# A change to a kernel

A Trainium2 kernel in raw Bass. Each change is traced through the code before it is run; then its result is given, and at the end why.

## The inputs

From the reference program:

~~~python
D_MODEL = 1024
BATCH = 1
SEQ = 1024
DEPTH = 1
DEC_BATCH = 8
DEC_SEQ = 4
PAST_LEN = 8192
PAGE_SIZE = 128
CONV_WIDTH = D_MODEL
CONV_K = 3
GDN_HEADS = 8
GDN_DK = 128
GDN_DV = 128
GDN_CONV_K = 4
GDN_CHUNK = 64
GDN_QK = GDN_HEADS * GDN_DK
GDN_V = GDN_HEADS * GDN_DV
GDN_CONV_CH = 2 * GDN_QK + GDN_V
MEM_TOKENS = 256
MEM_HEADS = 4
MEM_HEAD_DIM = D_MODEL // MEM_HEADS
MEM_Q = MEM_HEADS * MEM_HEAD_DIM
PEER_HEADS = 8
PEER_N_KEYS = 128
PEER_N_EXPERTS = PEER_N_KEYS * PEER_N_KEYS
PEER_D_KEY = 256
PEER_D_HALF = PEER_D_KEY // 2
PEER_TOPK = 16
PEER_BLOCK = 256
N_BRANCHES = 3
EPS = 1e-6
SPLITS = (CONV_WIDTH, CONV_WIDTH, CONV_WIDTH,
          GDN_QK, GDN_QK, GDN_V, GDN_V, GDN_HEADS, GDN_HEADS,
          MEM_Q, N_BRANCHES * D_MODEL)
IN_COLS = 3 * CONV_WIDTH + 2 * GDN_QK + 2 * GDN_V + 2 * GDN_HEADS + MEM_Q + N_BRANCHES * D_MODEL
kernel_name = 'hybrid_conv_gdn_mem_peer_step'
~~~

The reference program's inputs, by name, type and shape:

~~~text
x_prompt: float32 [1, 1024, 1024]
x_sample: float32 [8, 4, 1024]
mem_prompt: float32 [1, 256, 1024]
cache_mem_k: float32 [1, 8, 256, 4, 256]
cache_mem_v: float32 [1, 8, 256, 4, 256]
state_conv: float32 [1, 8, 2, 1024]
state_gdn_conv: float32 [1, 8, 3, 3072]
state_gdn: float32 [1, 8, 8, 128, 128]
norm_mix_g: float32 [1, 1024]
w_in: float32 [1, 1024, 11280]
conv_w: float32 [1, 3, 1024]
gdn_conv_w: float32 [1, 4, 3072]
gdn_a_log: float32 [1, 8]
gdn_dt_bias: float32 [1, 8]
gdn_norm_g: float32 [1, 128]
mem_norm_g: float32 [1, 1024]
w_mem_kv: float32 [1, 1024, 2048]
w_br_conv: float32 [1, 1024, 1024]
w_br_gdn: float32 [1, 1024, 1024]
w_br_mem: float32 [1, 1024, 1024]
w_out: float32 [1, 1024, 1024]
norm_ffn_g: float32 [1, 1024]
peer_w_q: float32 [1, 1024, 2048]
peer_sub_keys: float32 [1, 2, 8, 128, 128]
peer_u: float32 [1, 16384, 1024]
peer_v: float32 [1, 16384, 1024]
final_norm_g: float32 [1024]
~~~

## The kernel

This version passes the check below. Parts that the changes do not touch are left out, as marked.

~~~python
from contextlib import ExitStack
import concourse.bass as bass
from concourse import mybir
P = 128
F32 = mybir.dt.float32
F32R = mybir.dt.float32r
I32 = mybir.dt.int32
U32 = mybir.dt.uint32
ALU = mybir.AluOpType
ACT = mybir.ActivationFunctionType
X = mybir.AxisListType.X
ds = bass.ds
D = 1024
KT = D // P
TP = 1024
NB, TS = 8, 4
NS = NB * TS
N = TP + NS
NCH = 3
CH = N // NCH
NT = 9
CK, GK = 3, 4
H = 8
M = 256
MT = M // P
MH = 4
TOPK = 16
# ... lines 28 to 33 left out
A_GAIN = A_TAP + CK
A_ROWS = A_GAIN + 4
MIX, FFN, FINAL, MEM = range(4)
G_TAP = NB * (GK - 1)
G_ROWS = G_TAP + GK
A_OUT = (NB + 1) * (CK - 1)
G_OUT = (NB + 1) * (GK - 1)
def chunk(c):
    return slice(c * CH, (c + 1) * CH)
class Weights:
    def __init__(self, nc, ctx, name, slots_of=None):
        def sem(n):
            return nc.alloc_semaphore(f"{name}_{n}")
# ... lines 47 to 57 left out
        self.high = [ctx.enter_context(nc.sbuf_tensor(f"{name}_high{s}", [P, KT, P], F32R)) for s in range(2)]
        self.low = [ctx.enter_context(nc.sbuf_tensor(f"{name}_low{s}", [P, KT, P], F32R)) for s in range(2)]
def load_weights(sp, wt, dram, column, w, s, first=False):
# ... lines 61 to 65 left out
def cut_weights(pool, wt, s, turn, w, first=False):
# ... lines 67 to 74 left out
def multiply(pe, wt, high, low, banks, s, rows=P, cut=None):
# ... lines 76 to 86 left out
    def __init__(self, eng, sem, base=0):
        self.eng, self.sem, self.base, self.n = eng, sem, base, 0
# ... lines 89 to 110 left out
        def sb(name, shape):
            return ctx.enter_context(nc.sbuf_tensor("su_" + name, shape, F32))
        def sem(name):
            return nc.alloc_semaphore("su_" + name)
# ... lines 115 to 120 left out
        sq = sb("sq", [P, 3, CH])
        root, rinv = sb("root", [P, CH]), sb("rinv", [P, CH])
        full = sb("full", [P, 4, CH])
        ps_t = ctx.enter_context(nc.psum_tensor("su_t", [P, 3, 512], F32))
# ... lines 125 to 130 left out
        turned, mem_kept, x_kept, x_saved = sem("turned"), sem("mem_kept"), sem("x_kept"), sem("x_saved")
        squared, summed, rooted, inverted = sem("squared"), sem("summed"), sem("rooted"), sem("inverted")
# ... lines 133 to 135 left out
        block = ctx.enter_context(nc.Block())
# ... lines 137 to 224 left out
            def turn(kind, t):
                arrive(kind, t)
                size = P if kind == "mem" else x_size[t]
                for half in range(2):
                    q = 2 * t + half + (0 if kind == "mem" else 2 * MT)
                    bank_free(q)
                    for c in range(4):
                        at = (4 * half + c) * P
                        last = pe.transpose(ps_t[:, q % 3, c * P:c * P + size], slot(kind, t)[0:size, at:at + P],
                                            k["ident"][0:size, 0:size])
                    last.then_inc(turned, 1)
# ... lines 236 to 456 left out
    starts, total = {}, 0
    for name, tiles, _ in RUNS:
# ... lines 459 to 463 left out
        def sb(name, shape, dt=F32):
            return ctx.enter_context(nc.sbuf_tensor(name, shape, dt))
        def sem(name):
            return nc.alloc_semaphore(name)
        ps = ctx.enter_context(nc.psum_tensor("p_in", [P, 2, 4, 512], F32))
# ... lines 469 to 485 left out
        stored = [sem("stored0"), sem("stored1")]
# ... lines 487 to 489 left out
        block = ctx.enter_context(nc.Block())
# ... lines 491 to 506 left out
        def _(pool):
            with pool.Fori(1, total // 2) as i:
                for u in range(2):
                    cut_weights(pool, wt, u, i, 2 * i + u)
# ... lines 511 to 692 left out
SCALE = (D // MH) ** -0.5
# ... lines 694 to 698 left out
        def sb(name, shape, dt=F32):
            return ctx.enter_context(nc.sbuf_tensor(name, shape, dt))
        def sem(name):
            return nc.alloc_semaphore("ap_" + name)
        q = sb("ap_q", [P, 2, KT, P])
        probs = sb("ap_probs", [P, 2, MH, M])
        top, bias, total, inv = (sb("ap_" + n, [P, 2, MH]) for n in ("top", "bias", "total", "inv"))
# ... lines 706 to 708 left out
        ps_t = ctx.enter_context(nc.psum_tensor("ap_t", [P, MH * MT, P], F32))
        ps_o = ctx.enter_context(nc.psum_tensor("ap_o_ps", [P, KT, P], F32))
        landed = [sem("landed0"), sem("landed1")]
        stored = [sem("stored0"), sem("stored1")]
        scored, topped, biased, raised, own, normed, turned, kept, summed, out_kept = (
            sem(n) for n in ("scored", "topped", "biased", "raised", "own", "normed", "turned", "kept", "summed", "out_kept"))
        block = ctx.enter_context(nc.Block())
        @block.sync
        def _(sp):
            def load(t, s, first=False):
                if not first:
                    sp.wait_ge(scored, t - 1)
                sp.dma_start(q[:, s, :, :], tmp["mq"][:, :, ds(t * P, P)]).then_inc(landed[s], 16)
            for s in range(2):
                load(s, s, first=True)
            for b in range(NB):
                load_cache(sp, io, cache, cache_in, "cache_mem_k", b)
            with sp.Fori(1, tiles // 2) as i:
                for s in range(2):
                    load(2 * i + s, s)
        @block.gpsimd
        def _(pool):
            with pool.Fori(0, tiles // 2) as i:
                for s in range(2):
                    pool.wait_ge(out_kept, 2 * i + s + 1)
                    pool.dma_start(tmp["ym"][:, :, ds((2 * i + s) * P, P)], o[:, s, :, :]).then_inc(stored[s], 16)
            for s in range(2):
                pool.wait_ge(stored[s], 16 * (tiles // 2))
# ... lines 737 to 748 left out
            def values(i, s):
                t = 2 * i + s
                pe.wait_ge(normed, t + 1)
                for b in range(MH * MT):
                    last = pe.transpose(ps_t[:, b, :], probs[:, s, b // MT, (b % MT) * P:(b % MT + 1) * P], k["ident"][:, :])
                last.then_inc(turned, 1)
                pe.wait_ge(kept, t + 1)
                for c in range(KT):
                    for m in range(MT):
                        last = pe.matmul(ps_o[:, c, :], v_rows[:, m, c * P:(c + 1) * P], pT[:, s, (c // 2) * MT + m, :],
                                         start=(m == 0), stop=(m == MT - 1))
                last.then_inc(summed, 1)
# ... lines 761 to 807 left out
            def turn(i, kind=None):
                for s in range(2):
                    t = 2 * i + s
                    dve.wait_ge(scored, t + 1)
                    dve.reduce_max(top[:, s, :], ps_s[:, :, :], X).then_inc(topped, 1)
                    norm(t, s)
                    if s == 1:
                        outputs(i, t - 1, 0, first=(kind == "first"))
                    elif kind != "first":
                        outputs(i - 1, t - 1, 1, first=(kind == "second"))
# ... lines 818 to 822 left out
def attend_samples(nc, k, io, tmp, cache, cache_in):
    R = MH * TS
    with ExitStack() as ctx:
        def sb(name, shape, dt=F32):
            return ctx.enter_context(nc.sbuf_tensor(name, shape, dt))
        def sem(name):
            return nc.alloc_semaphore("as_" + name)
# ... lines 830 to 833 left out
        top, bias, total, inv = (sb("as_" + n, [P, 1]) for n in ("top", "bias", "total", "inv"))
        pT = sb("as_pT", [P, MT, P])
        o = sb("as_o", [P, KT, NS])
        ps_t = ctx.enter_context(nc.psum_tensor("as_t", [P, 4, 4, P], F32))
        ps_s = ctx.enter_context(nc.psum_tensor("as_s", [P, 512], F32))
        ps_o = ctx.enter_context(nc.psum_tensor("as_o_ps", [P, KT, NS], F32))
        q_in, zeroed, padded, turned, kept, kept_act, scored, summed, out_kept, stored = (
            sem(n) for n in ("q_in", "zeroed", "padded", "turned", "kept", "kept_act", "scored", "summed", "out_kept", "stored"))
        soft = sem("soft")
        block = ctx.enter_context(nc.Block())
        @block.sync
        def _(sp):
            sp.dma_start(q[:, :, :], tmp["mq"][:, :, TP:N]).then_inc(q_in, 16)
            for b in range(NB):
                sp.wait_ge(turned, 4 * (b + 1))
                load_cache(sp, io, cache, cache_in, "cache_mem_v", b)
            sp.wait_ge(out_kept, 1)
            sp.dma_start(tmp["ym"][:, :, TP:N], o[:, :, :]).then_inc(stored, 16)
            sp.wait_ge(stored, 16)
# ... lines 853 to 879 left out
        def _(act):
            for g in range(0, 4 * NB, 2):
                act.wait_ge(turned, g + 1)
                if g >= 8:
                    act.wait_ge(scored, g // 4 - 1)
                act.copy(kT[:, (g // 4) % 2, 4 * (g % 2):4 * (g % 2) + 4, (g // 2 % 2) * P:(g // 2 % 2 + 1) * P],
                         ps_t[:, g % 4, :, :]).then_inc(kept_act, 1)
            act.wait_ge(soft, 1)
            act.mul(bias[:, :], top[:, :], -SCALE).then_inc(soft, 1)
            act.wait_ge(soft, 2)
            act.activation(probs[:, :], ps_s[:, 0:M], ACT.Exp, bias=bias[:, 0:1], scale=SCALE,
                           accum_out=total[:, 0:1]).then_inc(soft, 1)
        @block.tensor
        def _(pe):
            def turn(b):
                pe.wait_ge(cache_in[b], 16)
                for g in range(4 * b, 4 * b + 4):
                    if g >= 4:
                        pe.wait_ge(kept if g % 2 else kept_act, (g - 4) // 2 + 1)
                    for c in range(4):
                        at = (4 * (g % 2) + c) * P
                        last = pe.transpose(ps_t[:, g % 4, c, :], cache[:, b, g // 2 % 2, at:at + P], k["ident"][:, :])
                    last.then_inc(turned, 1)
# ... lines 903 to 928 left out
HG = H // 2
# ... lines 930 to 932 left out
def over_columns(values, columns=P):
    return values.unsqueeze(2).broadcast_to([values.shape[0], values.shape[1], columns])
def decay_sums(nc, k):
    with ExitStack() as ctx:
        def sem(name):
            return nc.alloc_semaphore("sums_" + name)
        ps = ctx.enter_context(nc.psum_tensor("sums_ps", [P, 3, NT * H], F32))
        summed, masked, done = sem("summed"), sem("masked"), sem("done")
        block = ctx.enter_context(nc.Block())
        @block.tensor
        def _(pe):
            for n, mask in enumerate(("upto", "after", "ones")):
                last = pe.matmul(ps[:, n, :], k[mask][:, :], k["glog"][:, :, :], start=True, stop=True)
            last.then_inc(summed, 1)
        @block.scalar
        def _(act):
            act.wait_ge(summed, 1)
            act.activation(k["decays"][:, :, :, :], ps[:, :, :], ACT.Exp).then_inc(done, 1)
        @block.vector
        def _(dve):
            dve.wait_ge(done, 1)
            dve.tensor_tensor(k["beta_decay"][:, :, :], k["beta"][:, :, :], k["decays"][:, 0, :, :], ALU.mult)
# ... lines 955 to 967 left out
def delta_prompt(nc, k, io, tmp, S_seq, S_seq_in):
    chunks = TP // P
    NL = len(LEVELS)
    with ExitStack() as ctx:
        def sb(name, dt=F32):
            return [ctx.enter_context(nc.sbuf_tensor(f"dp_{name}{g}", [P, HG, P], dt)) for g in range(2)]
        def sem(name):
            return nc.alloc_semaphore("dp_" + name)
# ... lines 976 to 987 left out
        banks = ctx.enter_context(nc.psum_tensor("dp_ps", [P, 2, 4, HG, P], F32))
        landed = [sem("landed0"), sem("landed1")]
        stored = [sem("stored0"), sem("stored1")]
# ... lines 991 to 995 left out
        block = ctx.enter_context(nc.Block())
# ... lines 997 to 1043 left out
            def turn(out, src):
                for h in range(HG):
                    last = pe.transpose(out[:, h, :], src[:, h, :], k["ident"][:, :])
                return last
# ... lines 1048 to 1143 left out
        def _(act):
# ... lines 1145 to 1151 left out
            def root(n, g, summed, rooted, out):
# ... lines 1153 to 1214 left out
                    own.did(pool.tensor_tensor(weight[g][:, :, :], over_heads(k["after"][:, :]), over_columns(beta), ALU.mult))
# ... lines 1216 to 1235 left out
        def _(dve):
# ... lines 1237 to 1267 left out
            def chunk_turn(i, s, kind=None):
# ... lines 1269 to 1283 left out
                    dve.tensor_tensor(inv[g][:, :, :], over_heads(k["ident"][:, :]), Lm[g][:, 0, :, :], ALU.subtract)
                    dve.wait_ge(m["turned1"], n + 1)
                    dve.tensor_tensor(invT[g][:, :, :], over_heads(k["ident"][:, :]), B(g, 2), ALU.subtract).then_inc(m["inv_ready"], 1)
# ... lines 1287 to 1289 left out
                for lv in range(1, NL):
                    for g in range(2):
                        n = 2 * t + g
                        dve.wait_ge(m["grown"], level_at(t, lv - 1, g, NL - 1))
                        if lv < NL - 1:
                            at = blocks_of(inv[g], lv, 0)
                            dve.tensor_tensor(at, at, packed(B(g, 0), lv), ALU.subtract)
                        at = blocks_of(invT[g], lv, 1)
# ... lines 1298 to 1342 left out
def delta_samples(nc, k, io, tmp, S, S_in):
    levels = [s for s in LEVELS if s < TS]
    last_tile = NT - 1
    with ExitStack() as ctx:
        def sb(name, shape, dt=F32):
            return ctx.enter_context(nc.sbuf_tensor("ds_" + name, shape, dt))
        def sem(name):
            return nc.alloc_semaphore("ds_" + name)
        qkv = sb("qkv", [P, 3, H, NS])
        z = sb("z", [P, H, NS])
        upto, after = sb("upto", [NS, NS]), sb("after", [NS, NS])
        sq, root, rinv = sb("sq", [P, 2, H, NS]), sb("root", [P, 2, H, NS]), sb("rinv", [P, 2, H, NS])
# ... lines 1355 to 1358 left out
        sums, beta_decay = sb("sums", [NS, 2, H]), sb("beta_decay", [NS, H])
# ... lines 1360 to 1370 left out
        ps = ctx.enter_context(nc.psum_tensor("ds_ps", [P, 8, 512], F32))
        landed, made, did_pe, did_act, stored, S_step = (
# ... lines 1373 to 1376 left out
        block = ctx.enter_context(nc.Block())
        def cols(b, rows=P, n=NS):
            return ps[0:rows, b, 0:H * n].rearrange("p (h n) -> p h n", n=n)
        def wide(b, rows=NS):
# ... lines 1381 to 1383 left out
        def _(sp):
            sp.dma_start(qkv[:, :, :, :], tmp["qkv"][:, :, TP:N].rearrange("p (a h) n -> p a h n", h=H)).then_inc(landed, 16)
            sp.dma_start(z[:, :, :], tmp["z"][:, :, TP:N]).then_inc(landed, 16)
            sp.wait_ge(made, 21)
            sp.dma_start(tmp["yb"][:, :, TP:N], y[:, :, :]).then_inc(stored, 16)
            for h in range(H):
                sp.wait_ge(S_step, 2 * h + 2)
                sp.dma_start(io["out_gdn_s"][:, h].rearrange("b d e -> d b e"), S[:, :, h, :]).then_inc(stored, 16)
            sp.wait_ge(stored, 16 * (H + 1))
# ... lines 1393 to 1410 left out
            own.did(dve.tensor_tensor(after[:, :], k["after"][0:NS, 0:NS], k["same_seq"][:, :], ALU.mult))
# ... lines 1412 to 1434 left out
            dve.tensor_tensor(inv[:, :, :], over_heads(k["ident"][0:NS, 0:NS], H), Lm[:, 0, :, :], ALU.subtract)
            dve.wait_ge(did_pe, 4)
            own.did(dve.tensor_tensor(invT[:, :, :], over_heads(k["ident"][0:NS, 0:NS], H), cols(6, NS), ALU.subtract))
# ... lines 1438 to 1502 left out
            def turn(out, src, n):
                for h in range(H):
                    last = pe.transpose(out[:, h, :], src[:, h, :], k["ident"][0:n, 0:n])
                return last
# ... lines 1507 to 1551 left out
def multiply_by_rows(pe, wt, high, low, banks, s, cut=None, row_done=None):
# ... lines 1553 to 1564 left out
def merge_branches(nc, k, io, tmp, x2T, high, low, wt, wt_next, gain):
    stages = (("ya", "w_br_conv"), ("yb", "w_br_gdn"), ("ym", "w_br_mem"))
    W0 = 3 * KT
    units = NCH * KT
    with ExitStack() as ctx:
        def sb(name, shape, dt=F32):
            return ctx.enter_context(nc.sbuf_tensor("mb_" + name, shape, dt))
        def sem(name):
            return nc.alloc_semaphore("mb_" + name)
        ps = ctx.enter_context(nc.psum_tensor("mb_ps", [P, 2, 4, 512], F32))
        raw = sb("raw", [P, KT, N])
        gate = sb("gate", [P, 2, N])
# ... lines 1577 to 1581 left out
        root, rinv = gate[:, 0, chunk(0)], gate[:, 0, chunk(1)]
        sq = [gate[:, 1, chunk(n)] for n in range(NCH)]
# ... lines 1584 to 1591 left out
        squared, summed, rooted, inverted, normed, h_high_made, h_low_made, x2_out = (
            sem(n) for n in ("squared", "summed", "rooted", "inverted", "normed", "h_high_made", "h_low_made", "x2_out"))
        block = ctx.enter_context(nc.Block())
# ... lines 1595 to 1647 left out
        def _(pe):
# ... lines 1649 to 1672 left out
            def rows(u, kks, cut=False):
# ... lines 1674 to 1775 left out
        def _(dve):
# ... lines 1777 to 1781 left out
            def weigh(st, i, s):
# ... lines 1783 to 1786 left out
                for n in range(NCH):
                    at = merged[:, ds(c, 1), chunk(n)].rearrange("p o n -> p (o n)") if st == 0 else part[:, s, chunk(n)]
# ... lines 1789 to 1793 left out
            def weigh_last():
# ... lines 1795 to 1797 left out
                for n in range(NCH):
                    dve.tensor_tensor(part[:, 1, chunk(n)], ps[:, 1, n, 0:CH], gate[:, 1, chunk(n)], ALU.mult).then_inc(weighed, 1)
                    dve.wait_ge(weighed, n + 1)
                    at = merged[:, KT - 1, chunk(n)]
# ... lines 1802 to 1810 left out
            def scale(n, cs):
# ... lines 1812 to 1857 left out
ROUTE_TILES = 2 * H + 4
SPREAD_TILES = 44
STASHED = ROUTE_TILES + SPREAD_TILES
# ... lines 1861 to 1864 left out
class Acts:
    def __init__(self, nc, ctx):
        def sb(name, shape, dt=F32):
            return ctx.enter_context(nc.sbuf_tensor("ea_" + name, shape, dt))
        def sem(name):
            return nc.alloc_semaphore("ea_" + name)
        self.u_raw = sb("u_raw", [P, 2, D])
        self.uT_high = [sb(f"uT_high{s}", [P, KT, P], F32R) for s in range(2)]
        self.uT_low = [sb(f"uT_low{s}", [P, KT, P], F32R) for s in range(2)]
        self.coef = sb("coef", [P, 2, N])
        self.ps_t = ctx.enter_context(nc.psum_tensor("ea_t", [P, 2, 4, P], F32))
        self.banks = ctx.enter_context(nc.psum_tensor("ea_banks", [P, NCH, 512], F32))
        self.u_in = [sem("u_in0"), sem("u_in1")]
        self.u_turned, self.uT_high_made, self.uT_low_made = sem("u_turned"), sem("uT_high_made"), sem("uT_low_made")
        self.chunk_done, self.chunk_kept = sem("chunk_done"), sem("chunk_kept")
        self.stored = [sem("stored0"), sem("stored1")]
def load_u(eng, acts, io, e, s):
    eng.dma_start(acts.u_raw[:, s, :], io["peer_u"][ds(e * P, P), :]).then_inc(acts.u_in[s], 16)
def turn_u(pe, k, acts, half, s, first=False):
# ... lines 1884 to 1888 left out
        last = pe.transpose(acts.ps_t[:, c // 4, c % 4, :], acts.u_raw[:, s, c * P:(c + 1) * P], k["ident"][:, :])
# ... lines 1890 to 1900 left out
def raise_u(act, acts, io, e, s, before, more=True):
# ... lines 1902 to 1907 left out
        last = act.copy(acts.uT_high[s][:, 4 * b:4 * b + 4, :], acts.ps_t[:, b, :, :])
    last.then_inc(acts.uT_high_made, 1)
def gelu_chunk(act, acts, tmp, half, s, n, q, first=False):
# ... lines 1911 to 1914 left out
    if n == NCH - 1:
        act.wait_ge(acts.chunk_kept, q + 1)
        act.dma_start(tmp["acts"][ds(2 * half + s, 1), :, :].rearrange("o p n -> p (o n)"), acts.coef[:, s, :]).then_inc(acts.stored[s], 16)
def cut_u(dve, acts, e, s):
    dve.wait_ge(acts.uT_high_made, e + 1)
    for b in range(2):
        last = dve.tensor_tensor(acts.uT_low[s][:, 4 * b:4 * b + 4, :], acts.ps_t[:, b, :, :],
                                 acts.uT_high[s][:, 4 * b:4 * b + 4, :].bitcast(F32), ALU.subtract)
    last.then_inc(acts.uT_low_made, 1)
def acts_end(e):
    return 6 * e + 6 if e < 2 * H else 12 * H + 3 * (e - 2 * H) + 3
def top_experts(nc, k, io, tmp, high, low, room, picks, wt, acts):
# ... lines 1927 to 1929 left out
    with ExitStack() as ctx:
        def sb(name, shape, dt=F32):
            return ctx.enter_context(nc.sbuf_tensor("tk_" + name, shape, dt))
        def sem(name):
            return nc.alloc_semaphore("tk_" + name)
        ps = ctx.enter_context(nc.psum_tensor("tk_ps", [P, 3, 512], F32))
# ... lines 1936 to 1941 left out
        rows = free[:, 3 * NT * P:6 * NT * P].rearrange("q (t n c) -> q t n c", t=NT, n=3)
        cand = free[:, 6 * NT * P:6 * NT * P + NT * PAIRS].rearrange("q (t c) -> q t c", t=NT)
        top = [sb(f"top{s}", [P, NT, TOPK]) for s in range(2)]
        at = [sb(f"at{s}", [P, NT, TOPK], U32) for s in range(2)]
        keys_in = [sem("keys_in0"), sem("keys_in1")]
        turned, keysT_kept, padded = sem("turned"), sem("keysT_kept"), sem("padded")
# ... lines 1948 to 1950 left out
        sums = sb("sums", [P, NT, TOPK])
# ... lines 1952 to 1957 left out
        shifted, total, inv = sb("shifted", [P, NT, TOPK]), sb("total", [P, NT]), sb("inv", [P, NT])
# ... lines 1959 to 1961 left out
        block = ctx.enter_context(nc.Block())
        @block.sync
        def _(sp):
            for s in range(2):
                load_u(sp, acts, io, s, s)
            for w in range(tiles):
                if w >= 2:
                    sp.wait_ge(turned, w - 1)
                sp.dma_start(keys[:, w % 2, :], io["peer_sub_keys"][w % 2, w // 2]).then_inc(keys_in[w % 2], 16)
            with sp.Fori(1, tiles // 2) as i:
                for u in range(2):
                    load_weights(sp, wt, io["peer_w_q"], (2 * i + u) * P, 2 * i + u, u)
# ... lines 1974 to 1989 left out
        def _(pool):
            for s in range(2):
                pool.memset(qT[s][:, N:NT * P], 0.0).then_inc(padded, 1)
            cut_queries(pool, 1, 0)
            with pool.Fori(1, H - 1) as i:
                cut_queries(pool, i, 1)
                cut_queries(pool, i + 1, 0)
                pick_keys(pool, i - 1)
            cut_queries(pool, H - 1, 1)
            pick_keys(pool, H - 2)
            pick_keys(pool, H - 1)
# ... lines 2001 to 2003 left out
        def _(pe):
            def product(i, u, first=False):
                w, q = 2 * i + u, 12 * i + 6 * u
                pe.wait_ge(wt.low_made, w + 1)
                for n in range(NCH):
                    if not first:
                        pe.wait_ge(acts.chunk_kept, q + n - 2)
# ... lines 2011 to 2016 left out
            def scores(i, u, first=False):
                w = 2 * i + u
                pe.wait_ge(acts.chunk_kept, 12 * i + 6 * u + 3)
# ... lines 2020 to 2032 left out
            for w in range(tiles):
# ... lines 2034 to 2036 left out
                pe.transpose(ps[:, w % 2, 0:P], keys[:, w % 2, :], k["ident"][:, :]).then_inc(turned, 1)
# ... lines 2038 to 2064 left out
        def _(act):
# ... lines 2066 to 2072 left out
            def keep_q(i, u):
                for n in range(NCH):
                    act.wait_ge(acts.chunk_done, 12 * i + 6 * u + n + 1)
                    act.copy(qT[u][:, chunk(n)], acts.banks[:, n, 0:CH]).then_inc(acts.chunk_kept, 1)
# ... lines 2077 to 2116 left out
        def _(dve):
            cut_u(dve, acts, 0, 0)
            for w in range(tiles):
                dve.wait_ge(turned, w + 1)
# ... lines 2121 to 2150 left out
            def select(h, own):
                for a0, a1, nb, at0 in ((0, TOP_A, TOPK, 0), (TOP_A, TOPK, TOP_B, WIDE)):
                    one = top[0][:, :, a0:a1].unsqueeze(3).broadcast_to([P, NT, a1 - a0, nb])
                    two = top[1][:, :, 0:nb].unsqueeze(2).broadcast_to([P, NT, a1 - a0, nb])
                    pairs = cand[:, :, at0:at0 + (a1 - a0) * nb].rearrange("p t (a b) -> p t a b", b=nb)
# ... lines 2156 to 2175 left out
                dve.tensor_tensor(shifted[:, :, :], sums[:, :, :], over_columns(sums[:, :, 0], TOPK), ALU.subtract).then_inc(shifted_done, 1)
# ... lines 2177 to 2244 left out
def spread_gates(nc, k, io, tmp, high, low, room, picks, wt, acts):
    UN = 4
    BT = GATE_BLOCK
    blocks = N // BT
    units = 2 * BT // UN
    per_tile = units // 4
    SLOTS = 3
    with ExitStack() as ctx:
        def sb(name, shape, dt=F32):
            return ctx.enter_context(nc.sbuf_tensor("sg_" + name, shape, dt))
        def sem(name):
            return nc.alloc_semaphore("sg_" + name)
# ... lines 2257 to 2263 left out
        ps = ctx.enter_context(nc.psum_tensor("sg_ps", [P, SLOTS, UN, P], F32))
        cut, now_made, hot_made, spread, kept = (sem(n) for n in ("cut", "now_made", "hot_made", "spread", "kept"))
        stored = [sem("stored0"), sem("stored1")]
# ... lines 2267 to 2272 left out
        def _(dve):
# ... lines 2274 to 2277 left out
            def round_of(i, first=False):
                if not first:
                    dve.wait_ge(hot_made, units * i)
                dve.tensor_copy(now, chosen[:, :, ds(i * 2 * BT, 2 * BT)]).then_inc(now_made, 1)
                dve.wait_ge(now_made, i + 1)
                for r in range(units):
                    s = r % SLOTS
                    if not (first and r < SLOTS):
                        dve.wait_ge(spread, units * i + r - (SLOTS - 1))
                    for u in range(UN):
                        at = r * UN + u
# ... lines 2289 to 2301 left out
        def _(pe):
            def unit(i, r, first=False):
                s = r % SLOTS
                pe.wait_ge(hot_made, units * i + r + 1)
                if not (first and r < SLOTS):
                    pe.wait_ge(kept, units * i + r - (SLOTS - 1))
# ... lines 2308 to 2325 left out
        def _(act):
            def keep(i, r):
                act.wait_ge(spread, units * i + r + 1)
                at = r * UN % BT
                act.copy(out[r * UN // BT][:, :, at:at + UN], ps[:, r % SLOTS, :, :].rearrange("p n i -> p i n")).then_inc(kept, 1)
            def round_of(i, first=False):
                for r in range(units):
                    if r * UN % BT == 0 and not first:
                        act.wait_ge(stored[r * UN // BT], 16 * i)
# ... lines 2335 to 2345 left out
            for s in range(2):
                act.wait_ge(acts.stored[s], 16 * (STASHED // 2))
        @block.sync
        def _(sp):
            with sp.Fori(0, rounds) as i:
                for bs in range(2):
                    sp.wait_ge(kept, units * i + (bs + 1) * units // 2)
                    sp.dma_start(tmp["gates"][ds(2 * i + bs, 1), :, :, :].rearrange("o j i n -> j (o i) n"), out[bs]).then_inc(stored[bs], 16)
            for bs in range(2):
                sp.wait_ge(stored[bs], 16 * rounds)
def experts(nc, k, io, tmp, high, low, yT, acts, wt):
    pairs = STASHED // 2
    assert 2 * STASHED == NE // P
    units = KT * NCH
    STASH, LIVE = 0, 1
    with ExitStack() as ctx:
        def sb(name, shape, dt=F32):
            return ctx.enter_context(nc.sbuf_tensor("ex_" + name, shape, dt))
        def sem(name):
            return nc.alloc_semaphore("ex_" + name)
        gate = sb("gate", [P, 2, N])
        kept = sb("kept", [P, N])
        c_high = [[sb(f"c_high{a}{s}", [P, N], F32R) for s in range(2)] for a in range(2)]
        c_low = [[sb(f"c_low{a}{s}", [P, N], F32R) for s in range(2)] for a in range(2)]
        v_raw = wt.raw
        ps_y = ctx.enter_context(nc.psum_tensor("ex_y", [P, 3, 512], F32))
# ... lines 2372 to 2378 stand in the diff
            return 2 * g + s + (STASHED if kind == LIVE else 0)
        def first_chunk(g, s):
            return 3 * (STASHED + 2 * g + s) + 48
        @block.sync
        def _(sp):
            def load_gate(kind, g, s, slot, first=False):
                j = turn_of(kind, g, s)
                if not first:
                    sp.wait_ge(coef_low, j - 1)
                sp.dma_start(gate[:, slot, :].rearrange("p (b n) -> p b n", n=GATE_BLOCK),
                             tmp["gates"][:, :, ds(tile_of(kind, g, s), 1), :].rearrange("b j o n -> j b (o n)")).then_inc(gate_in[slot], 16)
            def load_kept(g, s, weighed_before=None):
                if weighed_before is not None:
                    sp.wait_ge(weighed, weighed_before)
                sp.dma_start(kept[:, :], tmp["acts"][ds(2 * g + s, 1), :, :].rearrange("o p n -> p (o n)")).then_inc(kept_in, 16)
            def load_v(kind, g, m):
                for s in range(2):
                    if m is not None:
                        sp.wait_ge(v_low_made, 2 * m + s - 1)
                    sp.dma_start(v_raw[:, s, :, :].rearrange("p c d -> p (c d)"),
                                 io["peer_v"][ds(tile_of(kind, g, s) * P, P), :]).then_inc(v_in[s], 16)
# ... lines 2400 to 2404 left out
            for c in range(KT):
                sp.dma_start(yT[:, c, :], tmp["x2T"][:, c, :]).then_inc(x2_in, 16)
            load_gate(LIVE, 0, 0, 0)
            def turn(g):
                load_gate(LIVE, g - 1, 1, 1)
                load_v(LIVE, g - 1, 2 * g - 1)
                load_gate(STASH, g, 0, 0)
                load_kept(g, 0, turn_of(STASH, g, 0) - 2)
                load_gate(STASH, g, 1, 1)
                load_v(STASH, g, 2 * g)
                load_kept(g, 1, turn_of(STASH, g, 0) + 1)
                load_gate(LIVE, g, 0, 0)
# ... lines 2417 to 2430 stand in the diff
                    c, n = q // NCH, q % NCH
# ... lines 2432 to 2442 stand in the diff
                products(g, 0)
                values(LIVE, 2 * g - 1, 4 * g)
                if not last:
                    turn_u(pe, k, acts, half + 1, 0)
                products(g, 1)
                values(STASH, 2 * g, 4 * g + 2)
            half = STASHED // 2
            turn_u(pe, k, acts, half, 1)
            products(0, 0)
            turn_u(pe, k, acts, half + 1, 0)
            products(0, 1)
            values(STASH, 0, 2, first=True)
# ... lines 2455 to 2461 stand in the diff
                for s in range(2):
                    act.wait_ge(v_in[s], 16 * m + 16)
                    if before is not None:
                        act.wait_ge(multiplied, before)
                    act.copy(v_high[s][:, :, :], v_raw[:, s, :, :]).then_inc(v_high_made, 1)
            def raise_coef(kind, g, s, slot):
                j = turn_of(kind, g, s)
                act.wait_ge(weighed, j + 1)
                act.copy(c_high[kind][s][:, :], gate[:, slot, :]).then_inc(coef_high, 1)
            def gelu(g, s, first=False):
                q = first_chunk(g, s)
                for n in range(NCH):
                    act.wait_ge(acts.chunk_done, q + n + 1)
                    if n == 0 and not first:
                        act.wait_ge(weighed, turn_of(LIVE, g - 1, s) + 1)
                    act.activation(acts.coef[:, s, chunk(n)], acts.banks[:, n, 0:CH], ACT.Gelu).then_inc(acts.chunk_kept, 1)
# ... lines 2478 to 2491 left out
                gelu(g, 1)
            raise_next(0, 1)
            raise_coef(STASH, 0, 0, 0)
            raise_v(0)
            gelu(0, 0, first=True)
            raise_coef(STASH, 0, 1, 1)
            raise_next(1, 0)
            raise_coef(LIVE, 0, 0, 0)
            gelu(0, 1, first=True)
            with act.Fori(1, pairs - 2) as g:
                turn(g)
            turn(pairs - 2, left=1)
# ... lines 2504 to 2510 stand in the diff
                dve.wait_ge(gate_in[slot], 16 * nth + 16)
                if kind == LIVE:
                    dve.wait_ge(acts.chunk_kept, first_chunk(g, s) + NCH)
                    coef = acts.coef[:, s, :]
                else:
                    dve.wait_ge(kept_in, 16 * (2 * g + s) + 16)
                    coef = kept[:, :]
                dve.tensor_tensor(gate[:, slot, :], gate[:, slot, :], coef, ALU.mult).then_inc(weighed, 1)
            def cut_coef(kind, g, s, slot):
                j = turn_of(kind, g, s)
                dve.wait_ge(coef_high, j + 1)
                dve.tensor_tensor(c_low[kind][s][:, :], gate[:, slot, :], c_high[kind][s][:, :].bitcast(F32), ALU.subtract).then_inc(coef_low, 1)
            def cut_v(m, s, v_high=wt.high, v_low=wt.low):
                dve.wait_ge(v_high_made, 2 * m + s + 1)
                dve.tensor_tensor(v_low[s][:, :, :], v_raw[:, s, :, :], v_high[s][:, :, :].bitcast(F32), ALU.subtract).then_inc(v_low_made, 1)
            def sum_up(m, a=0, b=units):
                for q in range(a, b):
                    c, n = q // NCH, q % NCH
                    dve.wait_ge(multiplied, m * units + q + 1)
                    at = yT[:, c, chunk(n)]
                    dve.tensor_tensor(at, at, ps_y[:, n, 0:CH], ALU.add).then_inc(summed, 1)
# ... lines 2532 to 2561 left out
            sum_up(0)
            with dve.Fori(1, pairs - 1) as g:
                turn(g)
            g = pairs - 1
            turn(g, last=True)
            m = 2 * g
            sum_up(m, 0, 6)
            weigh(LIVE, g, 1, 1, 2 * g + 1)
            sum_up(m, 6, 12)
            cut_coef(LIVE, g, 1, 1)
            sum_up(m, 12, 16)
            cut_v(m + 1, 0, acts.uT_high, acts.uT_low)
# ... lines 2574 to 2656 stand in the diff
    norm_mix_g=(1, D), w_in=(D, COL_GATE + 3 * D), conv_w=(CK, D), gdn_conv_w=(GK, 3 * D),
    gdn_a_log=(H,), gdn_dt_bias=(H,), gdn_norm_g=(P,), mem_norm_g=(1, D), w_mem_kv=(D, 2 * D),
    w_br_conv=(D, D), w_br_gdn=(D, D), w_br_mem=(D, D), w_out=(D, D), norm_ffn_g=(1, D),
    peer_w_q=(D, 2 * D), peer_sub_keys=(2, H, P, P), peer_u=(NE, D), peer_v=(NE, D), final_norm_g=(1, D))
OUTS = dict(
    out_y=(N, D), out_mem_k=(M, D), out_mem_v=(M, D), out_conv_p=(CK - 1, D), out_gconv_p=(GK - 1, 3 * D),
    out_gdn_p=(H, P, P), out_conv_s=(NB * (CK - 1), D), out_gconv_s=(NB * (GK - 1), 3 * D),
    out_gdn_s=(NB, H, P, P))
def build(nc, io):
    tmp = {name: nc.dram_tensor("tmp_" + name, shape, F32, kind="Internal").ap()
           for name, shape in dict(
               xT=(P, KT, N), ya=(P, KT, N), qkv=(P, 3 * KT, N), z=(P, KT, N), mq=(P, KT, N), gate=(P, 3 * KT, N),
               ym=(P, KT, N), yb=(P, KT, N), x2T=(P, KT, N), gates=(N // GATE_BLOCK, P, P, GATE_BLOCK),
               acts=(STASHED, P, N)).items()}
    with ExitStack() as ctx:
        def sb(name, shape, dt=F32):
            return ctx.enter_context(nc.sbuf_tensor(name, shape, dt))
# ... lines 2674 to 2678 left out
        def gain(n):
            return k["chan_a"][:, :, A_GAIN + n:A_GAIN + n + 1]
        with ExitStack() as memory:
            kT = memory.enter_context(nc.sbuf_tensor("kT", [P, KT, M], F32))
            v_rows = memory.enter_context(nc.sbuf_tensor("v_rows", [P, MT, D], F32))
            with nc.cleanup_on_exit(), ExitStack() as part:
# ... lines 2685 to 2689 left out
                with nc.sbuf_tensor("xT", [P, KT, N], F32) as xT, nc.sbuf_tensor("w_ab", [P, KT, 2 * H], F32) as w_ab:
                    start_up(nc, k, io, tmp, xT, high, low, wt, w_ab, w_ab_high, w_ab_low, kT, v_rows)
                project_in(nc, k, io, tmp, high, low, wt, w_ab_high, w_ab_low)
            with nc.cleanup_on_exit(), ExitStack() as part:
                cache = part.enter_context(nc.sbuf_tensor("cache", [P, NB, MT, D], F32))
                cache_in = [nc.alloc_semaphore(f"cache_in{b}") for b in range(NB)]
                attend_prompt(nc, k, io, tmp, kT, v_rows, cache, cache_in)
                attend_samples(nc, k, io, tmp, cache, cache_in)
        with nc.cleanup_on_exit(), ExitStack() as part:
# ... lines 2699 to 2702 left out
            S_seq_in = nc.alloc_semaphore("S_seq_in")
            delta_prompt(nc, k, io, tmp, S_seq, S_seq_in)
            delta_samples(nc, k, io, tmp, S_seq, S_seq_in)
        with nc.cleanup_on_exit(), nc.sbuf_tensor("yT", [P, KT, N], F32) as yT:
            with ExitStack() as part:
                high = part.enter_context(nc.sbuf_tensor("h2_high", [P, KT, N], F32R))
                low = part.enter_context(nc.sbuf_tensor("h2_low", [P, KT, N], F32R))
                with nc.cleanup_on_exit(), ExitStack() as streams:
                    wt_merge = Weights(nc, streams, "w_mb")
                    wt_keys = Weights(nc, streams, "w_tk", slots_of=wt_merge)
                    merge_branches(nc, k, io, tmp, yT, high, low, wt_merge, wt_keys, gain(FFN))
                    acts = Acts(nc, streams)
                    with nc.sbuf_tensor("picks", [P, 2 * NT * TOPK * TOPK], F32) as picks:
# ... lines 2716 to 2722 stand in the diff
    from concourse.bass_utils import run_bass_kernel_spmd as _run
    nc = _bacc.Bacc("TRN2", target_bir_lowering=False, num_devices=1)
    tokens = [_np.reshape(inputs[name], (-1, D)) for name in ("x_prompt", "x_sample")]
    named = dict(inputs, x=_np.concatenate(tokens), mem=inputs["mem_prompt"])
    io, arrays = {}, {}
    for name, shape in SHAPES.items():
        arrays["in_" + name] = _np.ascontiguousarray(_np.reshape(named[name], shape))
        io[name] = nc.dram_tensor("in_" + name, shape, F32, kind="ExternalInput").ap()
    for name, shape in OUTS.items():
        io[name] = nc.dram_tensor(name, shape, F32, kind="ExternalOutput").ap()
    build(nc, io)
    r = _run(nc, [arrays], core_ids=[0]).results[0]
# ... lines 2735 to 2739 left out
~~~

## The check

Each version is built for the chip and then run in the instruction-level simulator with its race detector on. The run must end, and the outputs must be finite and agree with the reference within bounds. A version can fail by a data race, a semaphore race, a deadlock, NaN or inf, wrong values, a read of memory that it has not written, or a refusal by the build. The simulator fills memory that was never written with NaN and refuses most reads of bytes that still belong to an earlier tile.

## Change 1, to the kernel above

~~~diff
--- before.py
+++ after.py
@@ -2372,7 +2372,20 @@
         x2_in, kept_in, weighed, coef_high, coef_low, v_high_made, v_low_made, multiplied, summed = (
             sem(n) for n in ("x2_in", "kept_in", "weighed", "coef_high", "coef_low", "v_high_made", "v_low_made", "multiplied", "summed"))
         gate_in, v_in = ([sem(f"{n}{s}") for s in range(2)] for n in ("gate_in", "v_in"))
+        out_total, out_root, out_rinv = (sb(n, [P, NT]) for n in ("out_total", "out_root", "out_rinv"))
+        gain_in, out_turned, out_squared, out_rooted, out_inverted, out_scaled = (
+            sem(n) for n in ("gain_in", "out_turned", "out_squared", "out_rooted", "out_inverted", "out_scaled"))
+        out_stored = [sem(f"out_stored{j}") for j in range(3)]
+        out_rows = [acts.u_raw[:, 0, :], acts.u_raw[:, 1, :], kept[:, 0:D]]
+        out_gain, out_squares = gate[:, 0, 0:D], acts.coef[:, 0, 0:D]
+        out_banks = [acts.ps_t[:, :, :, :].rearrange("p b c n -> p (b c) n"),
+                     acts.banks[:, 0:2, :].rearrange("p b (c n) -> p (b c) n", n=P),
+                     ps_y[:, 1:3, :].rearrange("p b (c n) -> p (b c) n", n=P)]
+        out_size = [P, P, CH - 2 * P]
+        LAST = 2 * pairs - 1
         block = ctx.enter_context(nc.Block())
+        def last_bank(q):
+            return (acts.banks[:, 2, 0:CH], ps_y[:, 0, 0:CH])[q % 2]
         def turn_of(kind, g, s):
             return 4 * g + s + (2 if kind == LIVE else 0)
         def tile_of(kind, g, s):
@@ -2417,14 +2430,23 @@
             with sp.Fori(1, pairs) as g:
                 turn(g)
             load_gate(LIVE, pairs - 1, 1, 1)
-            load_v(LIVE, pairs - 1, 2 * pairs - 1)
+            load_v(LIVE, pairs - 1, LAST)
+            sp.wait_ge(coef_low, turn_of(LIVE, pairs - 1, 0) + 1)
+            sp.dma_start(out_gain, io["final_norm_g"].rearrange("o d -> (o d)").partition_broadcast(P)).then_inc(gain_in, 16)
+            for t in range(NT):
+                n, j = t // 3, t % 3
+                sp.wait_ge(out_scaled, t + 1)
+                at = n * CH + j * P
+                sp.dma_start(io["out_y"][at:at + out_size[j], :], out_rows[j][0:out_size[j], :]).then_inc(out_stored[j], 16)
+            for j in range(3):
+                sp.wait_ge(out_stored[j], 16 * NCH)
         @block.tensor
         def _(pe):
             def products(g, s):
                 e = STASHED + 2 * g + s
                 for n in range(NCH):
                     act_chunk(pe, acts, high, low, e, s, n, first_chunk(g, s) + n)
-            def values(kind, m, coefs, first=False, v_high=wt.high, v_low=wt.low):
+            def values(kind, m, coefs, first=False):
                 pe.wait_ge(coef_low, coefs)
                 pe.wait_ge(v_low_made, 2 * m + 2)
                 for q in range(units):
@@ -2432,11 +2454,39 @@
                     if not (first and q < 3):
                         pe.wait_ge(summed, m * units + q - 2)
                     for s in range(2):
-                        for x, y in ((v_high[s], c_high[kind][s]), (v_high[s], c_low[kind][s]), (v_low[s], c_high[kind][s])):
+                        for x, y in ((wt.high[s], c_high[kind][s]), (wt.high[s], c_low[kind][s]), (wt.low[s], c_high[kind][s])):
                             last = pe.matmul(ps_y[:, n, 0:CH], x[:, c, :], y[:, chunk(n)],
-                                             start=(s == 0 and x is v_high[0] and y is c_high[kind][0]),
-                                             stop=(s == 1 and x is v_low[1]))
+                                             start=(s == 0 and x is wt.high[0] and y is c_high[kind][0]),
+                                             stop=(s == 1 and x is wt.low[1]))
                     last.then_inc(multiplied, 1)
+            def turn_out(q):
+                n, c = q // KT, q % KT
+                pe.wait_ge(summed, LAST * units + q + 1)
+                for j in range(3):
+                    if n and c == 0:
+                        pe.wait_ge(out_scaled, 3 * (n - 1) + j + 1)
+                    at = n * CH + j * P
+                    last = pe.transpose(out_banks[j][0:out_size[j], c, :], yT[:, c, at:at + out_size[j]], k["ident"][:, :])
+                    if c == KT - 1:
+                        last.then_inc(out_turned, 1)
+            def last_values():
+                pe.wait_ge(coef_low, 4 * pairs)
+                pe.wait_ge(v_low_made, 2 * LAST + 2)
+                pe.wait_ge(acts.chunk_kept, first_chunk(pairs - 1, 1) + NCH)
+                pe.wait_ge(acts.uT_low_made, 2 * STASHED)
+                for q in range(units):
+                    n, c = q // KT, q % KT
+                    pe.wait_ge(summed, LAST * units + q - 1)
+                    for s in range(2):
+                        for x, y in ((acts.uT_high[s], c_high[LIVE][s]), (acts.uT_high[s], c_low[LIVE][s]), (acts.uT_low[s], c_high[LIVE][s])):
+                            last = pe.matmul(last_bank(q), x[:, c, :], y[:, chunk(n)],
+                                             start=(s == 0 and x is acts.uT_high[0] and y is c_high[LIVE][0]),
+                                             stop=(s == 1 and x is acts.uT_low[1]))
+                    last.then_inc(multiplied, 1)
+                    if q >= 2:
+                        turn_out(q - 2)
+                for q in range(units - 2, units):
+                    turn_out(q)
             def turn(g, last=False):
                 half = STASHED // 2 + g
                 turn_u(pe, k, acts, half, 1)
@@ -2455,7 +2505,7 @@
             with pe.Fori(1, pairs - 1) as g:
                 turn(g)
             turn(pairs - 1, last=True)
-            values(LIVE, 2 * pairs - 1, 4 * pairs, v_high=acts.uT_high, v_low=acts.uT_low)
+            last_values()
         @block.scalar
         def _(act):
             def raise_v(m, before=None, v_high=wt.high):
@@ -2504,7 +2554,15 @@
             turn(pairs - 1, left=0)
             raise_coef(LIVE, pairs - 1, 1, 1)
             act.wait_ge(acts.chunk_done, first_chunk(pairs - 1, 1) + NCH)
-            raise_v(2 * pairs - 1, v_high=acts.uT_high)
+            raise_v(LAST, v_high=acts.uT_high)
+            for t in range(NT):
+                size = out_size[t % 3]
+                act.wait_ge(out_turned, t + 1)
+                act.activation(out_squares[0:size, :], out_banks[t % 3][0:size, :, :].rearrange("p c n -> p (c n)"), ACT.Square,
+                               accum_out=out_total[0:size, t:t + 1]).then_inc(out_squared, 1)
+                act.wait_ge(out_squared, t + 1)
+                act.activation(out_root[0:size, t:t + 1], out_total[0:size, t:t + 1], ACT.Sqrt, bias=k["eps"][0:size, 0:1],
+                               scale=1.0 / D).then_inc(out_rooted, 1)
         @block.vector
         def _(dve):
             def weigh(kind, g, s, slot, nth):
@@ -2574,83 +2632,31 @@
             sum_up(m, 16, 20)
             cut_v(m + 1, 1, acts.uT_high, acts.uT_low)
             sum_up(m, 20, units)
-            sum_up(m + 1)
-def norm_rows_out(nc, k, yT, gain_dram, dram):
-    with ExitStack() as ctx:
-        def sb(name, shape):
-            return ctx.enter_context(nc.sbuf_tensor("ro_" + name, shape, F32))
-        def sem(name):
-            return nc.alloc_semaphore("ro_" + name)
-        SLOTS = 3
-        gain = sb("gain", [P, D])
-        sq = sb("sq", [P, 3, N])
-        total = sb("total", [1, NT * P])
-        root, rinv = sb("root", [P, NT]), sb("rinv", [P, NT])
-        rows = sb("rows", [P, SLOTS, D])
-        ps = ctx.enter_context(nc.psum_tensor("ro_ps", [P, 2, 2, 512], F32))
-        row_sums = ctx.enter_context(nc.psum_tensor("ro_row_sums", [1, NCH, 512], F32))
-        sums = ctx.enter_context(nc.psum_tensor("ro_sums", [P, NT], F32))
-        gain_in, squared, summed, row_kept, in_columns, rooted, inverted, turned, scaled = (
-            sem(n) for n in ("gain_in", "squared", "summed", "row_kept", "in_columns", "rooted", "inverted", "turned", "scaled"))
-        stored = [sem(f"stored{s}") for s in range(SLOTS)]
-        size = [min(P, N - t * P) for t in range(NT)]
-        block = ctx.enter_context(nc.Block())
-        @block.tensor
-        def _(pe):
-            def turn(t):
-                if t >= 2:
-                    pe.wait_ge(scaled, t - 1)
+            def sum_last(n, c):
+                q = n * KT + c
+                dve.wait_ge(multiplied, LAST * units + q + 1)
+                at = yT[:, c, chunk(n)]
+                dve.tensor_tensor(at, at, last_bank(q), ALU.add).then_inc(summed, 1)
+            def scale_out(t):
+                size = out_size[t % 3]
+                dve.wait_ge(out_rooted, t + 1)
+                dve.reciprocal(out_rinv[0:size, t:t + 1], out_root[0:size, t:t + 1]).then_inc(out_inverted, 1)
+                dve.wait_ge(out_inverted, t + 1)
+                if t == 0:
+                    dve.wait_ge(gain_in, 16)
+                if t >= 3:
+                    dve.wait_ge(out_stored[t % 3], 16 * (t // 3))
+                dve.scalar_tensor_tensor(out=out_rows[t % 3][0:size, :],
+                                         in0=out_banks[t % 3][0:size, :, :].rearrange("p c n -> p (c n)"),
+                                         scalar=out_rinv[0:size, t:t + 1], in1=out_gain[0:size, :],
+                                         op0=ALU.mult, op1=ALU.mult).then_inc(out_scaled, 1)
+            for n in range(NCH):
                 for c in range(KT):
-                    last = pe.transpose(ps[0:size[t], t % 2, c // 4, (c % 4) * P:(c % 4 + 1) * P],
-                                        yT[:, c, t * P:t * P + size[t]], k["ident"][:, :])
-                last.then_inc(turned, 1)
-            for c in range(KT):
-                pe.wait_ge(squared, c + 1)
-                for n in range(NCH):
-                    last = pe.matmul(row_sums[0:1, n, 0:CH], k["ones"][:, 0:1], sq[:, c % 3, chunk(n)],
-                                     start=(c == 0), stop=(c == KT - 1))
-                last.then_inc(summed, 1)
-            turn(0)
-            pe.wait_ge(row_kept, 1 + NCH)
-            for t in range(NT):
-                last = pe.matmul(sums[:, t:t + 1], total[0:1, t * P:(t + 1) * P], k["ones"][0:1, 0:1], start=True, stop=True)
-            last.then_inc(in_columns, 1)
-            for t in range(1, NT):
-                turn(t)
-        @block.scalar
-        def _(act):
-            for c in range(KT):
-                if c >= 3:
-                    act.wait_ge(summed, c - 2)
-                act.activation(sq[:, c % 3, :], yT[:, c, :], ACT.Square).then_inc(squared, 1)
-            act.wait_ge(in_columns, 1)
-            act.activation(root[:, :], sums[:, :], ACT.Sqrt, bias=k["eps"][:, 0:1], scale=1.0 / D).then_inc(rooted, 1)
-        @block.vector
-        def _(dve):
-            dve.memset(total[:, N:NT * P], 0.0).then_inc(row_kept, 1)
-            dve.wait_ge(summed, KT)
-            for n in range(NCH):
-                dve.tensor_copy(total[:, chunk(n)], row_sums[0:1, n, 0:CH]).then_inc(row_kept, 1)
-            dve.wait_ge(rooted, 1)
-            dve.reciprocal(rinv[:, :], root[:, :]).then_inc(inverted, 1)
-            dve.wait_ge(inverted, 1)
-            dve.wait_ge(gain_in, 16)
-            for t in range(NT):
-                dve.wait_ge(turned, t + 1)
-                if t >= SLOTS:
-                    dve.wait_ge(stored[t % SLOTS], 16 * (t // SLOTS))
-                dve.scalar_tensor_tensor(out=rows[0:size[t], t % SLOTS, :],
-                                         in0=ps[0:size[t], t % 2, :, :].rearrange("p b n -> p (b n)"),
-                                         scalar=rinv[0:size[t], t:t + 1], in1=gain[0:size[t], :],
-                                         op0=ALU.mult, op1=ALU.mult).then_inc(scaled, 1)
-        @block.sync
-        def _(sp):
-            sp.dma_start(gain[:, :], gain_dram.rearrange("o d -> (o d)").partition_broadcast(P)).then_inc(gain_in, 16)
-            for t in range(NT):
-                sp.wait_ge(scaled, t + 1)
-                sp.dma_start(dram[t * P:t * P + size[t], :], rows[0:size[t], t % SLOTS, :]).then_inc(stored[t % SLOTS], 16)
-            for s in range(SLOTS):
-                sp.wait_ge(stored[s], 16 * len(range(s, NT, SLOTS)))
+                    sum_last(n, c)
+                    if n and c in (3, 5, 7):
+                        scale_out(3 * (n - 1) + (c - 3) // 2)
+            for t in range(NT - 3, NT):
+                scale_out(t)
 SHAPES = dict(
     x=(N, D), mem=(M, D), cache_mem_k=(NB, M, MH, D // MH), cache_mem_v=(NB, M, MH, D // MH),
     state_conv=(NB, CK - 1, D), state_gdn_conv=(NB, GK - 1, 3 * D), state_gdn=(NB, H, P, P),
@@ -2716,7 +2722,6 @@
                         top_experts(nc, k, io, tmp, high, low, yT, picks, wt_keys, acts)
                         spread_gates(nc, k, io, tmp, high, low, yT, picks, wt_merge, acts)
                     experts(nc, k, io, tmp, high, low, yT, acts, wt_merge)
-            norm_rows_out(nc, k, yT, io["final_norm_g"], io["out_y"])
 def kernel(**inputs):
     import numpy as _np
     import concourse.bacc as _bacc
~~~

### Trace

1. Hunks in order.
 - Hunk 1 adds `out_total`, `out_root`, `out_rinv` ([P, NT]), nine semaphores, and aliases. `out_rows` covers `u_raw` slots 0 and 1 and `kept`. `out_gain` is `gate` slot 0 and `out_squares` is `acts.coef` slot 0. `out_banks` is `ps_t`, `acts.banks` 0:2 and `ps_y` 1:3. It also adds `LAST` and `last_bank`.
 - Hunk 2 (sync) adds the gain load, nine stores to `out_y` and the final waits, and drops the `v_high`/`v_low` arguments of `values`.
 - Hunk 3 (PE) makes `values` use `wt.high`/`wt.low`, and adds `turn_out` and `last_values`.
 - Hunk 4 calls `last_values()`.
 - Hunk 5 (ACT) adds nine Square and Sqrt pairs.
 - Hunk 6 (DVE) replaces `sum_up(m + 1)` by `sum_last`/`scale_out` and removes `norm_rows_out`.
 - Hunk 7 removes the call to it.

2. Constants. H = 8 gives `ROUTE_TILES` = 20, so `STASHED` = 20 + 44 = 64, `pairs` = 32, `LAST` = 63, `units` = 24, and `LAST * units` = 1512. CH = 352, so `out_size` = [128, 128, 96], which covers 352 columns. The nine output tiles start at 352n + 128j and end at 704 + 256 + 96 = 1056 = N. The coverage is exact.

3. Does the PSUM aliasing keep accumulation away from the transposes? `last_bank` uses `acts.banks` bank 2 and `ps_y` bank 0. `out_banks` uses `ps_t` banks 0 and 1, `acts.banks` 0 and 1, and `ps_y` 1 and 2. That is eight separate banks, two accumulating and six turned, so no `start` of the accumulating products clears bits in a bank that holds turned rows.

4. Are those banks free when first written? Before q = 0, PE waits for `acts.chunk_kept` at `first_chunk(pairs - 1, 1) + NCH`, so every Gelu read of `acts.banks` is over. It also waits for `uT_low_made` at 128. `cut_u` reads `ps_t` and increments once per tile for 128 tiles, each behind `uT_high_made`, so the ACT copies are over too. For q = 1 into `ps_y` bank 0 the wait is `summed >= 1512`, which is all of m = 62. The first `turn_out(0)` waits for 1513, so `ps_y` 1:3 has been read. q = 0 needs only 1511 and writes `acts.banks` 2, which `ps_y` sums do not touch. All of these are ordered.

5. Weights of the last product. `raise_v(LAST, v_high=acts.uT_high)` follows the wait for the last `chunk_done`. `cut_v(m + 1, ...)` follows `v_high_made`. PE waits for `v_low_made` at 2 * 63 + 2 = 128. Both halves are therefore written before they are read.

6. Reused SBUF. The gain DMA waits for `coef_low` at `turn_of(LIVE, 31, 0) + 1` = 124 + 2 + 1 = 127. That count follows `cut_coef` of `gate` slot 0, which itself waited for ACT's `coef_high` copy. `kept` is last read by a DVE `weigh` far earlier. `u_raw` is last read by PE transposes whose results passed through `uT_low_made` before any `turn_out`. `acts.coef` slot 0 is last read by `weigh(LIVE, 31, 0, ...)`, ahead of the later sums that lead to `out_turned`. No unordered access shows here.

7. Operand forms. Transposes take [128, size] to `out_banks[j][0:size, c, :]` with the 128 by 128 identity, and each output lies inside one bank. `scalar_tensor_tensor` has one PSUM tensor (`in0`), with `in1` in SBUF and a [size, 1] scalar in SBUF, all starting at partition 0. The Trainium skill's PSUM page allows one PSUM tensor input to a VectorE instruction, so this is legal. `out_gain` and `out_rows` are each 1024 of at least 1024 columns. The three new SBUF tensors take tens of bytes per partition.

8. The PE and DVE loops, first trips. PE at q = 0 and q = 1 multiplies and increments `multiplied` to 1513 and 1514. DVE's `sum_last(0, 0)` waits for 1513 and raises `summed` to 1513. At q = 2, PE waits for `summed >= 1513`, multiplies into `acts.banks` 2 (already read), then runs `turn_out(0)`, which waits for 1513. This proceeds.
 Middle of chunk 0: at q = 9, PE multiplies (`multiplied` 1522), then `turn_out(7)` has c = 7 = KT - 1, so three transposes raise `out_turned` to 3. ACT then does Square and Sqrt for t = 0, 1, 2, and `out_rooted` reaches 3.

9. Question: can `turn_out(8)` get the scaled rows it needs? It runs on PE right after the matmuls of q = 10, which raise `multiplied` to 1523. Here n = 1, c = 0, so `if n and c == 0: pe.wait_ge(out_scaled, 3 * (n - 1) + j + 1)` waits for `out_scaled >= 1` at j = 0. The matmuls of q = 11 come after this wait in PE's program.

10. On DVE, `out_scaled` is raised only by `scale_out`. Its first call is under `if n and c in (3, 5, 7)`, after `sum_last(n, c)`. For n = 1, c = 3 that is `sum_last(1, 3)` with q = 8 + 3 = 11, which waits for `multiplied >= 1512 + 11 + 1 = 1524`. PE has delivered 1523 and is held in `turn_out(8)`.
 So PE waits for `scale_out(0)`, `scale_out(0)` sits behind `sum_last` of q = 11 in DVE's stream, and that sum waits for the PE matmul of q = 11. The cycle is closed.

11. Could anything break it? `multiplied` is raised once per q by `last.then_inc(multiplied, 1)`, and no other increment appears in `last_values`. `summed` cannot help: PE's pending wait is on `out_scaled`. Each engine has its own stream, and a wait stops the later instructions of that stream. The Trainium skill's TensorE page lets only LDWEIGHTS move ahead of matmuls, and MATMULs stay in program order, so q = 11 cannot complete first. ACT has already given `out_rooted` 3, so it plays no part. The second boundary has the same shape: `turn_out(16)` after q = 18 needs `out_scaled` 4, while `scale_out(3)` follows `sum_last(2, 3)` at q = 19. Even at the first boundary j = 1 and j = 2 need `out_scaled` 2 and 3, behind c = 5 and c = 7.

12. Remaining places. Sync waits for `out_scaled >= 1` before its first store and would stall too, with no cycle of its own. `out_stored` waits use 16 * (t // 3) per slot and three stores per slot, consistent with `16 * NCH`. Removing `norm_rows_out` leaves no wait on its semaphores in the printed lines.

13. Weighing. Buffers, banks, operands and counts hold on the printed lines up to this point. The PE and DVE cycle at q = 10 against q = 11 depends on no timing and arises on every schedule, near the end of `experts`. Some middle lines of the kernel are not printed, but the four statements in the cycle are. The forecast is a deadlock, with PE held on `out_scaled >= 1` and DVE on `multiplied >= 1524`.

Verdict before the run: it deadlocks (chance of passing: 3 in 100).

### Result

The version deadlocked.

~~~text
DeadlockException: Deadlock detected!
simulate(): machine quiescent with 55 timeline(s) still parked — deadlock:
  core 0 I-15812: parked on SemWait { wait: SyncWait { sync_type: semaphore, id: 193, ant_name: Some("ex_out_scaled"), wait_mode: sem_ge_imm, wait_value: Some(1), wait_reg: None }, receive_overhead_ns: 0 }
  core 0 I-17461: parked on SemWait { wait: SyncWait { sync_type: semaphore, id: 193, ant_name: Some("ex_out_scaled"), wait_mode: sem_ge_imm, wait_value: Some(1), wait_reg: None }, receive_overhead_ns: 29 }
~~~

## Trying a fix

Steps 9 to 11 found this cycle. Both quoted parks wait on `ex_out_scaled` for 1, matching `turn_out(8)` on PE and sync's first store; the message names no engine. The cut message shows no `multiplied` wait. With PE's order kept as it is, DVE must supply `out_scaled` 3 before `sum_last(1, 3)`.

~~~diff
--- before.py
+++ after.py
@@ -2654,6 +2654,6 @@
                 for c in range(KT):
                     sum_last(n, c)
-                    if n and c in (3, 5, 7):
-                        scale_out(3 * (n - 1) + (c - 3) // 2)
+                    if n and c < 3:
+                        scale_out(3 * (n - 1) + c)
             for t in range(NT - 3, NT):
                 scale_out(t)
~~~

The scales now follow the sums of q = 8, 9, 10, and of 16, 17, 18. Of the products, each needs only those PE issues before `turn_out(8)` or `turn_out(16)`, and its root is fed by `turn_out(7)` or `turn_out(15)`, which themselves wait for earlier sums. Tile numbers and store counts stay the same. The remaining risk is a race or refusal in the tail that the deadlock hid; steps 3 to 8 hold on recount. Chance of passing: 88 in 100.

The patched version passed the check.

The pass confirms that the scalings after the sums of q = 8 to 10 and 16 to 18 break both cycles; one hunk mends both boundaries. It is a cure in the simulator (not run on a chip). The sum of q = 9 now waits behind ACT's first Square and Sqrt; all three calls after c = 2 would also do, since q = 10 is the last product before `turn_out(8)`. The forecast's "steps 3 to 8 hold on recount" leans in part on left-out lines.

## Why change 1 failed

Each engine meets its waits in the program order of its own stream. The Trainium skill's TensorE page keeps MATMULs in program order, so a chip would hang too. Before the change, the products and sums ended in the block of `experts`. In `norm_rows_out` a scaling waited for its own `turned` count and an older store, and no product of `experts` stood behind `pe.wait_ge(scaled, t - 1)`.

The trace in hindsight. The forecast was right, and steps 9 and 10 decided it. Step 11's second boundary (`turn_out(16)` after q = 18, `scale_out(3)` after q = 19) recounts correctly, and the patched version moves that scaling as well. Step 6's last readers partly rest on left-out lines. The patched version keeps the aliased banks and buffers, and its pass settles those doubts for the simulator only.

To carry over. When one engine's product loop gains a wait for a buffer that a second engine frees, write out both program orders and check that neither the freeing step nor anything ahead of it in its own stream needs a product issued after that wait.
